# A change to a kernel

A Trainium2 kernel in Tile. Each change is traced through the code before it is run; then its result is given, and at the end why.

## The inputs

From the reference program:

~~~python
D_MODEL = 1024
BATCH = 1
SEQ = 256
DEPTH = 1
HEAD_DIM = 64
N_HEADS_MOBA = 8
N_HEADS_SB = 8
W_MOBA = N_HEADS_MOBA * HEAD_DIM
W_SB = N_HEADS_SB * HEAD_DIM
MOBA_BLOCK = 256
MOBA_TOPK = 3
Q_CHUNK = 128
PEER_HEADS = 8
PEER_NKEYS = 128
PEER_N_EXPERTS = PEER_NKEYS * PEER_NKEYS
PEER_QDIM = 256
PEER_HALF = PEER_QDIM // 2
PEER_TOPK = 16
PEER_TOK_CHUNK = 128
RMS_EPS = 1e-6
IN_SPLITS = [W_MOBA, W_MOBA, W_MOBA, W_SB, W_SB, W_SB, D_MODEL, D_MODEL]
IN_WIDTH = sum(IN_SPLITS)
kernel_name = "hybrid_moba_stickbreak_peer_block"
_drawn_inputs = setup_inputs
def setup_inputs(seed: int = 0) -> dict:
    key = jax.random.key(seed)
    ks = jax.random.split(key, 12)
    f32 = jnp.float32
    x = jax.random.normal(ks[0], (BATCH, SEQ, D_MODEL), f32)
    norm1_g = 1.0 + 0.01 * jax.random.normal(ks[1], (DEPTH, D_MODEL), f32)
    w_in = jax.random.normal(ks[2], (DEPTH, D_MODEL, IN_WIDTH), f32) * D_MODEL ** -0.5
    w_out_moba = jax.random.normal(ks[3], (DEPTH, W_MOBA, D_MODEL), f32) * W_MOBA ** -0.5
    w_out_sb = jax.random.normal(ks[4], (DEPTH, W_SB, D_MODEL), f32) * W_SB ** -0.5
    w_mix_out = jax.random.normal(ks[5], (DEPTH, D_MODEL, D_MODEL), f32) * D_MODEL ** -0.5
    norm2_g = 1.0 + 0.01 * jax.random.normal(ks[6], (DEPTH, D_MODEL), f32)
    peer_w_q = jax.random.normal(ks[7], (DEPTH, D_MODEL, PEER_HEADS * PEER_QDIM), f32) * D_MODEL ** -0.5
    peer_sub_keys = jax.random.normal(ks[8], (DEPTH, PEER_HEADS, 2, PEER_NKEYS, PEER_HALF), f32) * PEER_HALF ** -0.5
    peer_u = jax.random.normal(ks[9], (DEPTH, PEER_N_EXPERTS, D_MODEL), f32) * D_MODEL ** -0.5
    peer_v = jax.random.normal(ks[10], (DEPTH, PEER_N_EXPERTS, D_MODEL), f32) * PEER_HEADS ** -0.5
    final_norm_g = 1.0 + 0.01 * jax.random.normal(ks[11], (D_MODEL,), f32)
    return {"x": x, "norm1_g": norm1_g, "w_in": w_in, "w_out_moba": w_out_moba,
            "w_out_sb": w_out_sb, "w_mix_out": w_mix_out, "norm2_g": norm2_g,
            "peer_w_q": peer_w_q, "peer_sub_keys": peer_sub_keys, "peer_u": peer_u,
            "peer_v": peer_v, "final_norm_g": final_norm_g}
def setup_inputs(seed=0):
    import zlib
    import numpy as np
    out = dict(_drawn_inputs(seed))
    spreads = {}
    factors = {'norm1_g': 4.177, 'norm2_g': 17.073, 'final_norm_g': 32.009}
    for name, (base, spread) in spreads.items():
        noise = np.random.default_rng([zlib.crc32(name.encode()), seed]).standard_normal(out[name].shape)
        drawn = base * np.exp(spread * noise) if base else spread * noise
        out[name] = __import__('jax').numpy.asarray(drawn.astype(out[name].dtype))
    for name, factor in factors.items():
        out[name] = (out[name] * factor).astype(out[name].dtype)
    return out
~~~

## The kernel

This version passes the check below.

~~~python
from contextlib import ExitStack
import numpy as np
import concourse.bass as bass
import concourse.tile as tile
from concourse import mybir
from concourse._compat import with_exitstack
F32 = mybir.dt.float32
F32R = mybir.dt.float32r
BF = mybir.dt.bfloat16
U32 = mybir.dt.uint32
AF = mybir.ActivationFunctionType
ALU = mybir.AluOpType
AX = mybir.AxisListType
PSUM = bass.MemoryType.PSUM
D = 1024
T = 256
P = 128
NH = 8
EPS = 1e-6
NEG = -1.0e30
NB = 128
LAST = 3
WARM = 8
TOPK_RATE = 1.1
A_ACT = 2
PT = 128
SYNC = mybir.DependencyInfo(mybir.DependencyClass.Sync, mybir.DependencyReason.DATA)
TC_ARGS = dict(schedule_with_timeline_sim=True)
@with_exitstack
def block_kernel(ctx: ExitStack, tc, x, gt, gf_row, wf, skt, ut, v, consts, out):
    nc = tc.nc
    nc.scalar.preload_act_table_set("natural_log_exp_and_others")
    cp = ctx.enter_context(tc.tile_pool(name="const", bufs=1))
    rawp = ctx.enter_context(tc.tile_pool(name="raw", bufs=4))
    splp = ctx.enter_context(tc.tile_pool(name="split", bufs=2))
    psm = ctx.enter_context(tc.tile_pool(name="psm", bufs=4, space=PSUM))
    scp_stack = ctx.enter_context(ExitStack())
    scp = scp_stack.enter_context(tc.tile_pool(name="scores", bufs=1, side="right"))
    ident = cp.tile([P, P], F32, name="ident")
    iota = cp.tile([P, P], F32, name="iota")
    h = cp.tile([P, 2, D], F32, name="h")
    xh = cp.tile([P, 8, T], F32R, name="xh")
    xl = cp.tile([P, 8, T], F32R, name="xl")
    st = cp.tile([P, 32], F32, name="st")
    pcol = cp.tile([P, 1], F32, name="pcol")
    dp = ctx.enter_context(tc.tile_pool(name="dram", bufs=1, space=bass.MemoryType.DRAM))
    gd = dp.tile([P * NB * P, 1], F32, name="gd")
    gd3 = gd.rearrange("(j i t) c -> j (i t c)", j=P, i=NB)
    sc = [scp.tile([P, 16, P], F32, name=f"sc{tt}") for tt in range(2)]
    gts = cp.tile([P, 2, 8], F32, name="gts")
    nc.scalar.dma_start(gts, gt)
    nc.gpsimd.memset(ident, 0.0)
    nc.gpsimd.affine_select(ident, ident, pattern=[[-1, P]], compare_op=ALU.not_equal, fill=1.0, base=0,
                            channel_multiplier=1)
    def load_x(queue, c0, c1):
        for tt in range(2):
            queue.dma_start(h[:, tt, c0 * P:c1 * P], x[tt][:, c0 * P:c1 * P])
    load_x(nc.sync, 0, 2)
    load_x(nc.sync, 2, 4)
    fills = []
    fetched = 0
    def fetch(src):
        nonlocal fetched
        fetched += 1
        raw = rawp.tile([P, 1024], F32, name="raw", tag="raw")
        d = nc.sync.dma_start(raw, src)
        if fills and fetched % 2:
            with tc.issue_after(d.ins):
                fills.pop()()
        return raw
    ahead = rawp.tile([P, 2, 512], F32, name="raw", tag="raw")
    nc.scalar.dma_start(ahead[:, 0], wf[0][:, 0:512])
    load_x(nc.sync, 4, 8)
    nc.scalar.dma_start(ahead[:, 1], wf[0][:, 512:1024])
    zero = cp.tile([P, 512], BF, name="zero")
    nc.vector.memset(zero, 0.0)
    wu = psm.tile([P, 512], F32, name="pj", tag="pj")
    for i in range(WARM):
        nc.tensor.matmul(wu, zero[:, :P], zero, start=True, stop=True)
    last_hi = last_lo = None
    def split(src, shape, pool=splp, tag="w"):
        hi = pool.tile(shape, F32R, name=f"{tag}hi", tag=f"{tag}hi")
        nonlocal last_hi
        last_hi = nc.scalar.copy(hi, src)
        lo = pool.tile(shape, F32R, name=f"{tag}lo", tag=f"{tag}lo")
        nonlocal last_lo
        last_lo = nc.vector.tensor_sub(lo, src, hi.bitcast(F32))
        return hi, lo
    def load(src, shape, pool=splp):
        r = raw = fetch(src)
        if len(shape) == 3:
            r = raw.rearrange("p (a b) -> p a b", a=shape[1])
        return split(r, shape, pool)
    def mm3(o, terms, first=True, last=True):
        seq = [(ah, b) for ah, _, bh, bl in terms for b in (bh, bl)] + [(al, bh) for _, al, bh, _ in terms]
        for i, (a, b) in enumerate(seq):
            nc.tensor.matmul(o, a, b, start=first and i == 0, stop=last and i == len(seq) - 1)
    def proj_halves(idx, ah, al):
        ws = [load(wf[idx + i], [P, 8, P]) for i in range(2)]
        pss = [psm.tile([P, 512], F32, name="pj", tag="pj") for _ in range(2)]
        for c0 in (0, 4):
            for (wh, wl), ps in zip(ws, pss):
                mm3(ps[:, :T], [(wh[:, c], wl[:, c], ah[:, c], al[:, c]) for c in range(c0, c0 + 4)],
                    c0 == 0, c0 == 4)
        return [ps[:, :T] for ps in pss]
    def proj_t(idx, ah, al, parts=None):
        wh, wl = parts or load(wf[idx], [P, 8, P])
        ps = psm.tile([P, 512], F32, name="pj", tag="pj")
        mm3(ps[:, :T], [(wh[:, c], wl[:, c], ah[:, c], al[:, c]) for c in range(8)])
        return ps[:, :T]
    def rstd_of(ssq, r, t):
        nc.vector.tensor_scalar(ssq, ssq, 1.0 / D, EPS, op0=ALU.mult, op1=ALU.add)
        nc.scalar.activation(r, ssq, AF.Ln)
        nc.scalar.activation(r, r, AF.Exp, scale=-0.5)
        if r.shape[-1] == 1:
            nc.vector.scalar_tensor_tensor(t, r, ssq, r, op0=ALU.mult, op1=ALU.mult)
        else:
            nc.vector.tensor_mul(t, r, ssq)
            nc.vector.tensor_mul(t, t, r)
        nc.vector.tensor_scalar(t, t, -0.5, 1.5, op0=ALU.mult, op1=ALU.add)
        nc.vector.tensor_mul(r, r, t)
    with ExitStack() as fs:
        fp = fs.enter_context(tc.tile_pool(name="front", bufs=1))
        ap_ = fs.enter_context(tc.tile_pool(name="attn", bufs=3))
        ps2 = fs.enter_context(tc.tile_pool(name="ps2", bufs=2, space=PSUM))
        cst = fp.tile([P, 640], F32, name="cst")
        sks = fp.tile([P, 16, P], F32, name="sks")
        smask, dmask = cst[:, 0:128], cst[:, 128:512]
        negtri = fp.tile([P, P], F32R, name="negtri")
        zfill = fp.tile([P, 1024], F32, name="zfill")
        nc.gpsimd.memset(zfill, 0.0)
        negone = fp.tile([P, P], F32, name="negone")
        nc.gpsimd.memset(negone, -1.0)
        xt = fp.tile([P, 8, T], F32, name="xt")
        def turn(c0, n, oh, ol, tts=(0, 1)):
            dsts = []
            for tt in tts:
                tp = ps2.tile([P, 2, 4, P], F32, name="tp", tag="zz")[:, 0]
                for c in range(4):
                    nc.tensor.transpose(tp[:, c], h[:, tt, (c0 + c) * P:(c0 + c + 1) * P], ident)
                dst = (slice(None), slice(c0, c0 + 4), slice(tt * P, (tt + 1) * P))
                nc.vector.tensor_tensor(xt[dst], tp, gts[:, n, c0:c0 + 4].unsqueeze(2).to_broadcast([P, 4, P]),
                                        op=ALU.mult)
                dsts.append(dst)
            for dst in dsts:
                nc.scalar.copy(oh[dst], xt[dst])
                nc.vector.tensor_sub(ol[dst], xt[dst], oh[dst].bitcast(F32))
        def rows_factors(n, rb):
            o = 10 * n
            ssq = st[:, o:o + 4].rearrange("p (t f) -> p t f", t=2)
            r, t = st[:, o + 4:o + 6], st[:, o + 6:o + 8]
            nc.vector.tensor_add(t, ssq[:, :, 0], ssq[:, :, 1])
            rstd_of(t, r, st[:, o + 8:o + 10])
            ps = ps2.tile([P, 2, 512], F32, name="rb", tag="zz")[:, 0]
            for tt in range(2):
                dg = ap_.tile([P, P], F32, name="dg", tag="dg", bufs=2)
                nc.vector.tensor_scalar(dg, ident, r[:, tt:tt + 1], -1.0, op0=ALU.mult, op1=ALU.mult)
                nc.tensor.matmul(ps[:, tt * P:(tt + 1) * P], negone, dg, start=True, stop=True)
            nc.scalar.copy(rb, ps[:, :T])
            return [r[:, tt:tt + 1] for tt in range(2)]
        def squares(tt, half, n):
            sq = ap_.tile([P, 512], F32, name="sq", tag="pr0", bufs=2)
            o = 10 * n + 2 * tt + half
            return nc.scalar.activation(sq, h[:, tt, half * 512:(half + 1) * 512], AF.Square,
                                        accum_out=st[:, o:o + 1])
        rb1 = fp.tile([P, T], F32, name="rb1")
        with tc.manual_schedule(engines={mybir.EngineType.DVE, mybir.EngineType.Activation, mybir.EngineType.PE}):
            w0h = splp.tile([P, 8, P], F32R, name="whi", tag="whi")
            w0l = splp.tile([P, 8, P], F32R, name="wlo", tag="wlo")
            tps = [ps2.tile([P, 2, 2, T], F32, name="tp", tag="zz")[:, 0] for _ in range(2)]
            ps0 = psm.tile([P, 512], F32, name="pj", tag="pj")
            tps += [psm.tile([P, 2, T], F32, name="pj", tag="pj") for _ in range(2)]
            def turn_two(c):
                tp = tps[c // 2]
                for cc in range(2):
                    for tt in range(2):
                        nc.tensor.transpose(tp[:, cc, tt * P:(tt + 1) * P],
                                            h[:, tt, (c + cc) * P:(c + cc + 1) * P], ident)
                for cc in range(2):
                    nc.scalar.activation(xh[:, c + cc], tp[:, cc], AF.Copy, scale=gts[:, 0, c + cc:c + cc + 1])
                for cc in range(2):
                    nc.vector.scalar_tensor_tensor(xl[:, c + cc], tp[:, cc], gts[:, 0, c + cc:c + cc + 1],
                                                   xh[:, c + cc].bitcast(F32), op0=ALU.mult, op1=ALU.subtract)
            def w0_part(half, rest):
                cs = slice(4 * half, 4 * half + 4)
                w0 = ahead[:, half].rearrange("p (a b) -> p a b", a=4)
                if rest:
                    nc.vector.tensor_sub(w0l[:, cs], w0, w0h[:, cs].bitcast(F32))
                else:
                    nc.scalar.copy(w0h[:, cs], w0)
            def first_products(c, weights_rest):
                for a, b in ([(w0l, xh)] if weights_rest else [(w0h, xh), (w0h, xl)]):
                    nc.tensor.matmul(ps0[:, :T], a[:, c], b[:, c], start=b is xh and c == 0 and not weights_rest,
                                     stop=weights_rest and c == 7)
            turn_two(0)
            w0_part(0, False)
            turn_two(2)
            for c in (0, 1):
                first_products(c, False)
            turn_two(4)
            w0_part(0, True)
            w0_part(1, False)
            for c in (2, 3):
                first_products(c, False)
            turn_two(6)
            w0_part(1, True)
            for c in range(4):
                first_products(c, True)
            for c in range(4, 8):
                first_products(c, False)
            for c in range(4, 8):
                first_products(c, True)
            first = [ps0[:, :T], load(wf[1], [P, 8, P])]
            for tt in range(2):
                squares(tt, 0, 0)
                last = squares(tt, 1, 0)
        with tc.high_priority():
            r1 = rows_factors(0, rb1)
        with tc.issue_after(last.ins):
            nc.scalar.dma_start(cst, consts[:, 256:896])
        nc.scalar.copy(negtri, cst[:, 512:640])
        qk = {}
        vs = {}
        def qk_proj(name, base, scale):
            t = fp.tile([P, 4, T], F32, name=name)
            for m in range(4):
                if base + m == 0:
                    ps = first.pop(0)
                else:
                    ps = proj_t(base + m, xh, xl, first.pop(0) if first else None)
                nc.vector.scalar_tensor_tensor(t[:, m], ps, scale, rb1, op0=ALU.mult, op1=ALU.mult)
            qk[name] = t
        def pair_proj(idx0, ah, al, evac):
            pss = [psm.tile([P, 512], F32, name="pj", tag="pj") for _ in range(2)]
            for j in range(4):
                wh, wl = load(wf[idx0 + j], [P, 2, 512])
                for tt in range(2):
                    s = slice(tt * P, (tt + 1) * P)
                    for k, (a, w) in enumerate(((ah, wh), (al, wh), (ah, wl))):
                        for cc in range(2):
                            c = 2 * j + cc
                            nc.tensor.matmul(pss[tt], a[:, c, s], w[:, cc], start=k == 0 and c == 0,
                                             stop=k == 2 and c == 7)
            for tt in range(2):
                evac(tt, pss[tt])
        def v_proj(name, base):
            t = fp.tile([P, 2, 512], F32, name=name)
            pair_proj(base, xh, xl, lambda tt, ps: nc.scalar.activation(t[:, tt], ps, AF.Copy, scale=r1[tt]))
            vs[name] = t
        last_exp = None
        yh = {}
        yl = {}
        def pv(w, vt, yp, m):
            for s0, n, wc in ((0, 256, 0), (128, 128, 256)):
                for e in range(2):
                    c = (2 * m + e) * 64
                    nc.tensor.matmul(yp[e * 64:e * 64 + 64, s0:256], vt[:, s0 // 128, c:c + 64],
                                     w[:, e, wc:wc + n], start=s0 == 0, stop=s0 > 0)
            return yp
        def y_out(name, m, yp):
            nc.scalar.copy(yh[name][:, m], yp[:, :T])
            nc.vector.tensor_sub(yl[name][:, m], yp[:, :T], yh[name][:, m].bitcast(F32))
        def stick_pair(m):
            q, k, vt = qk["qb"], qk["kb"], vs["vb"]
            zz = ps2.tile([P, 2, 512], F32, name="z", tag="zz")
            z = zz[:, :, :384]
            for e in range(2):
                r = slice(e * 64, e * 64 + 64)
                nc.tensor.matmul(z[:, e, 0:256], k[r, m, 0:128], q[r, m, :],
                                 start=True, stop=False, skip_group_check=True)
            for e in range(2):
                r = slice(e * 64, e * 64 + 64)
                nc.tensor.matmul(z[:, e, 256:384], k[r, m, 128:256], q[r, m, 128:256],
                                 start=False, stop=False, skip_group_check=True)
            for b in (0, 256):
                zd = z[:, :, b:b + P]
                nc.vector.tensor_tensor(zd, zd, smask.unsqueeze(1).to_broadcast([P, 2, P]), op=ALU.add)
            t = ap_.tile([P, 2, 384], F32, name="t", tag="t", bufs=2)
            nc.scalar.activation(t, z, AF.Abs)
            nc.scalar.activation(t, t, AF.Exp, scale=-1.0)
            nc.scalar.activation(t, t, AF.Ln, bias=1.0)
            sp = ap_.tile([P, 2, 384], F32, name="sp", tag="sp", bufs=2)
            nc.vector.scalar_tensor_tensor(sp, z, 0.0, t, op0=ALU.max, op1=ALU.add)
            sph = ap_.tile([P, 2, 384], F32R, name="sph", tag="sph", bufs=1)
            nc.scalar.copy(sph, sp)
            spl = ap_.tile([P, 2, 384], F32R, name="spl", tag="spl", bufs=1)
            nc.vector.tensor_sub(spl, sp, sph.bitcast(F32))
            for e in range(2):
                nc.tensor.matmul(z[:, e, 128:256], negone, sp[:, e, 256:384], start=False, stop=False,
                                 skip_group_check=True)
            for e in range(2):
                nc.tensor.matmul(z[:, e], negtri, sph[:, e], start=False, stop=False, skip_group_check=True)
                nc.tensor.matmul(z[:, e], negtri, spl[:, e], start=False, stop=True, skip_group_check=True)
            w = ap_.tile([P, 2, 384], F32, name="w", tag="w", bufs=2)
            nonlocal last_exp
            last_exp = nc.scalar.activation(w, z, AF.Exp)
            return pv(w, vt, zz[:, 0], m)
        def moba_pair(m):
            q, k, vt = qk["qa"], qk["ka"], vs["va"]
            ss = ps2.tile([P, 2, 512], F32, name="s", tag="zz")
            for n, (qs, ks, o) in enumerate((((128, 256), (0, 256), 128), ((0, 128), (0, 128), 0))):
                for e in range(2):
                    r = slice(e * 64, e * 64 + 64)
                    nc.tensor.matmul(ss[:, e, o:o + ks[1]], q[r, m, qs[0]:qs[1]], k[r, m, 0:ks[1]],
                                     start=True, stop=True)
            s = ap_.tile([P, 2, 384], F32, name="sb", tag="sp", bufs=2)
            for e in range(2):
                nc.vector.scalar_tensor_tensor(s[:, e], dmask, 2.0 ** -(2 * m + e + 1), ss[:, e, :384],
                                               op0=ALU.mult, op1=ALU.add)
            mx = ap_.tile([P, 4, 2], F32, name="mx", tag="mx")
            blocks = (slice(0, 128), slice(128, 384))
            for b, bs in enumerate(blocks):
                nc.vector.tensor_reduce(mx[:, b], s[:, :, bs], AX.X, ALU.max, negate=True)
            p = ap_.tile([P, 2, 384], F32, name="p", tag="t", bufs=2)
            nonlocal last_exp
            for b, bs in enumerate(blocks):
                for e in range(2):
                    last_exp = nc.scalar.activation(p[:, e, bs], s[:, e, bs], AF.Exp, bias=mx[:, b, e:e + 1],
                                                    accum_out=mx[:, 2 + b, e:e + 1])
            nc.vector.reciprocal(mx[:, 2:4], mx[:, 2:4])
            for b, bs in enumerate(blocks):
                for e in range(2):
                    nc.vector.tensor_scalar(p[:, e, bs], p[:, e, bs], mx[:, 2 + b, e:e + 1], None, op0=ALU.mult)
            pt = ps2.tile([P, 2, 512], F32, name="pt", tag="zz")
            for e in range(2):
                for b in range(3):
                    nc.tensor.transpose(pt[:, e, b * P:(b + 1) * P], p[:, e, b * P:(b + 1) * P], ident)
            w = ap_.tile([P, 2, 384], F32, name="w", tag="w", bufs=2)
            nc.vector.tensor_copy(w, pt[:, :, :384])
            return pv(w, vt, pt[:, 0], m)
        def heads(name, fn):
            yh[name] = fp.tile([P, 4, T], F32R, name=f"yh{name}")
            yl[name] = fp.tile([P, 4, T], F32R, name=f"yl{name}")
            for m in range(4):
                y_out(name, m, fn(m))
        qk_proj("qb", 0, 0.125)
        qk_proj("kb", 4, 1.0)
        v_proj("vb", 8)
        heads("b", stick_pair)
        with tc.issue_after(last_exp.ins):
            nc.scalar.dma_start(iota, consts[:, 128:256])
            nc.scalar.dma_start(sks, skt)
            nc.scalar.dma_start(pcol, consts[:, 1152:1153])
            fills.extend(lambda i=i: nc.sync.dma_start(gd3[:, 1024 * i:1024 * (i + 1)], zfill) for i in range(16))
        qk_proj("qa", 12, 0.125)
        qk_proj("ka", 16, 1.0)
        v_proj("va", 20)
        heads("a", moba_pair)
        gate = {}
        gstack = ExitStack()
        gpool = gstack.enter_context(tc.tile_pool(name="gates", bufs=1, side="right"))
        for name, base in (("a", 24), ("b", 32)):
            gtile = gpool.tile([P, 8, T], F32, name=f"gate{name}")
            for m in range(8):
                ps = proj_t(base + m, xh, xl)
                nc.vector.tensor_mul(gtile[:, m], ps, rb1)
            gate[name] = gtile
        mh = fp.tile([P, 8, T], F32R, name="mh")
        ml = fp.tile([P, 8, T], F32R, name="ml")
        for j in range(4):
            prod = []
            for n, name in enumerate(("a", "b")):
                wh, wl = load(wf[40 + 4 * n + j], [P, 4, T])
                ps = psm.tile([P, 512], F32, name="pj", tag="pj")
                for bl in range(2):
                    cs = slice(bl * P, (bl + 1) * P)
                    mm3(ps[:, bl * T:(bl + 1) * T],
                        [(wh[:, c, cs], wl[:, c, cs], yh[name][:, c], yl[name][:, c]) for c in range(4)])
                g = gate[name][:, 2 * j:2 * j + 2]
                with tc.issue_after(last_exp.ins), tc.issue_after(last_hi.ins):
                    sig = nc.scalar.activation(g, g, AF.Sigmoid)
                pr = ap_.tile([P, 512], F32, name="pr", tag=f"pr{n}", bufs=2)
                nc.vector.tensor_mul(pr.rearrange("p (a b) -> p a b", a=2),
                                     gate[name][:, 2 * j:2 * j + 2], ps.rearrange("p (a b) -> p a b", a=2))
                prod.append(pr)
            nc.vector.tensor_add(prod[0], prod[0], prod[1])
            pr3 = prod[0].rearrange("p (a b) -> p a b", a=2)
            dst = (slice(None), slice(2 * j, 2 * j + 2))
            nc.scalar.copy(mh[dst], pr3)
            nc.vector.tensor_sub(ml[dst], pr3, mh[dst].bitcast(F32))
        with tc.issue_after(sig.ins):
            nc.scalar.preload_act_table_set("natural_log_exp_and_others")
        gstack.close()
        upool = fs.enter_context(tc.tile_pool(name="un", bufs=1, side="right"))
        uh = upool.tile([P, 8, T], F32R, name="uh")
        ul = upool.tile([P, 8, T], F32R, name="ul")
        rb2 = fp.tile([P, T], F32, name="rb2")
        for half in range(2):
            hs = slice(half * 512, (half + 1) * 512)
            def residual(tt, ps):
                nc.vector.tensor_add(h[:, tt, hs], h[:, tt, hs], ps)
                turn(4 * half, 1, uh, ul, (tt,))
            pair_proj(48 + 4 * half, mh, ml, residual)
            for tt in range(2):
                squares(tt, half, 1)
        with tc.high_priority():
            rows_factors(1, rb2)
        early = proj_halves(56, uh, ul)
        for m0 in range(0, 16, 4):
            sp2 = ps2.tile([P, 2, 4, P], F32, name="sps", tag="zz")
            sps = [sp2[:, tt] for tt in range(2)]
            qts = []
            for mm in range(4):
                m = m0 + mm
                ps = early.pop(0) if early else proj_t(56 + m, uh, ul)
                if mm % 2 == 0:
                    qt2 = ap_.tile([P, 512], F32, name="qt", tag=f"pr{mm // 2}", bufs=2)
                qt = qt2[:, mm % 2 * T:(mm % 2 + 1) * T]
                nc.vector.tensor_mul(qt, ps, rb2)
                qts.append(qt)
            for mm, qt in enumerate(qts):
                for tt in range(2):
                    nc.tensor.matmul(sps[tt][:, mm], qt[:, tt * P:(tt + 1) * P], sks[:, m0 + mm],
                                     start=True, stop=True)
            for tt in range(2):
                nc.scalar.copy(sc[tt][:, m0:m0 + 4], sps[tt])
            if m0 == 0:
                for c0 in range(0, 8, 2):
                    cs2 = slice(c0, c0 + 2)
                    nc.vector.tensor_mul(xt[:, cs2], xt[:, cs2], rb2.unsqueeze(1).to_broadcast([P, 2, T]))
                    nc.scalar.copy(xh[:, cs2], xt[:, cs2])
                    nc.vector.tensor_sub(xl[:, cs2], xt[:, cs2], xh[:, cs2].bitcast(F32))
    assert not fills
    wp = ctx.enter_context(tc.tile_pool(name="wbig", bufs=1))
    W = wp.tile([P, NB, T], F32, name="W")
    xsp = gqp = None
    scattered = []
    with ExitStack() as us:
        if True:
            up = us.enter_context(tc.tile_pool(name="upool", bufs=1))
            psg = us.enter_context(tc.tile_pool(name="psg", bufs=3, space=PSUM))
            pst = us.enter_context(tc.tile_pool(name="pst", bufs=1, space=PSUM))
            iT = up.tile([P, PT], F32, name="iT")
            niT = up.tile([P, PT], F32, name="niT")
            jT = up.tile([P, PT], F32, name="jT")
            gT = up.tile([P, PT], F32, name="gT")
            gS = up.tile([P, P], F32, name="gS")
            iS = up.tile([P, P], U32, name="iS")
            rows16 = up.tile([P, 16, 16], BF, name="rows16")
            r16 = W[:, 94:96, 128:256]
            nc.scalar.dma_start(r16, consts[:, 896:1152].rearrange("p (a b) -> p a b", a=2))
            nc.vector.tensor_copy(rows16.rearrange("p a b -> p (a b)").rearrange("p (a b) -> p a b", a=2), r16)
            def row(r, dt=F32, n=P):
                a = W[:, r, 128:128 + n]
                return a if dt == F32 else a.bitcast(dt)
            def best16(rows, cost):
                for n in range(2):
                    k = slice(8 * n, 8 * n + 8)
                    for vals, pos, src in rows:
                        nc.vector.max(vals[:, k], src)
                    for vals, pos, src in rows:
                        nc.vector.max_index(pos[:, k], vals[:, k], src)
                    if n == 0:
                        for vals, pos, src in rows:
                            nc.vector.match_replace(src, vals[:, k], src, -3.4e38)
                        yield 6 * cost
                yield 4 * cost
            def scatter():
                before = []
                for hd in range(NH):
                    now = []
                    for k in range(16 * hd, 16 * hd + 16):
                        d = nc.gpsimd.indirect_dma_start(gd[:, :], bass.IndirectOffsetOnAxis(ap=iS[:, k:k + 1], axis=0),
                                                         gS[:, k:k + 1], None, compute_op=ALU.add)
                        if now:
                            tc.declare_no_dep(d.ins, group=f"head{hd}", reason="the 16 places of a head differ")
                        for q in before:
                            tc.add_manual_dep(d.ins, q, SYNC, reason="places of the head before")
                        tc.add_to_no_dep_group(f"head{hd}", d.ins)
                        now.append(d.ins.name)
                    before = now
                scattered.extend(before)
            def topk_steps():
                sv = W[:, 64:66, 128:256]
                si = W[:, 66:68, 128:256].bitcast(U32)
                sx = [W[:, 96 + 8 * pp:104 + 8 * pp, 128:256].bitcast(BF) for pp in range(2)]
                cs, cpos = row(70), row(71, U32)
                cd = W[:, 72:80, 128:194]
                ge, sm = row(80), row(81, n=NH)
                rr, yy, yz, ab = row(82, U32), row(83, U32), row(84, U32), row(85, BF)[:, 0:P]
                eq = W[:, 86:94, 128:256].bitcast(BF)
                eq4 = eq.rearrange("p h (c k) -> p h c k", c=16)
                h4 = lambda t: t.rearrange("p (h k) -> p h k", h=NH)
                for tt in (1, 0):
                    for hd in range(NH):
                        k16 = slice(hd * 16, (hd + 1) * 16)
                        yield from best16([(sv[:, pp, k16], si[:, pp, k16], sc[tt][:, 2 * hd + pp])
                                           for pp in range(2)], 0.205)
                    sv4 = sv.rearrange("p c (h k) -> p c h k", h=NH)
                    for off, a0, na, wd in ((0, 0, 1, 16), (16, 1, 2, 8), (32, 3, 4, 4), (48, 7, 9, 2)):
                        nc.vector.tensor_tensor(
                            cd[:, :, off:off + na * wd].rearrange("p h (a b) -> p h a b", a=na),
                            sv4[:, 0, :, a0:a0 + na].unsqueeze(3).to_broadcast([P, NH, na, wd]),
                            sv4[:, 1, :, 0:wd].unsqueeze(2).to_broadcast([P, NH, na, wd]), op=ALU.add)
                    yield 1.0
                    for h0 in range(0, NH, 2):
                        k16 = [slice(hd * 16, (hd + 1) * 16) for hd in (h0, h0 + 1)]
                        pp, hh = h0 // 4, 4 * (h0 // 2 % 2)
                        nc.scalar.copy(sx[pp][:, hh:hh + 4].rearrange("p h (c k) -> p h c k", c=16),
                                       h4(si[:, pp])[:, hh:hh + 4].unsqueeze(3).to_broadcast([P, 4, 16, 16]))
                        yield from best16([(cs[:, k], cpos[:, k], cd[:, h0 + n]) for n, k in enumerate(k16)], 0.14)
                    cs3, ge3 = h4(cs), h4(ge)
                    nc.vector.tensor_tensor(ge3, cs3, cs3[:, :, 0:1].to_broadcast([P, NH, 16]), op=ALU.subtract)
                    nc.scalar.activation(ge, ge, AF.Exp)
                    nc.vector.tensor_scalar(rr, cpos, 4, None, op0=ALU.logical_shift_right)
                    nc.vector.tensor_scalar(yy, cpos, 15, 16, op0=ALU.bitwise_and, op1=ALU.bitwise_or)
                    nc.vector.tensor_tensor(yy, yy, rr, op=ALU.logical_shift_left)
                    yield 0.7
                    nc.vector.tensor_reduce(sm, ge3, AX.X, ALU.add)
                    nc.vector.reciprocal(sm, sm)
                    nc.vector.tensor_tensor(ge3, ge3, sm.unsqueeze(2).to_broadcast([P, NH, 16]), op=ALU.mult)
                    yield 0.5
                    res = [ge]
                    for pp in range(2):
                        if pp == 0:
                            nc.vector.tensor_scalar(yz, yy, 4, None, op0=ALU.logical_shift_right)
                            nc.vector.tensor_scalar(ab, yz, -1.0, None, op0=ALU.add)
                        else:
                            nc.vector.tensor_scalar(yz, yy, 15, None, op0=ALU.bitwise_and)
                            nc.vector.tensor_tensor(yz, yz, rr, op=ALU.logical_shift_right)
                            nc.vector.tensor_copy(ab, yz)
                        nc.vector.tensor_tensor(eq4, h4(ab).unsqueeze(2).to_broadcast([P, NH, 16, 16]),
                                                rows16.unsqueeze(1).to_broadcast([P, NH, 16, 16]), op=ALU.is_equal)
                        yield 1.6
                        nc.vector.tensor_tensor(eq, eq, sx[pp], op=ALU.mult)
                        yield 1.1
                        o = row(68 + pp)
                        for n in (8, 4, 2):
                            nc.vector.tensor_tensor(eq4[:, :, 0:n], eq4[:, :, 0:n], eq4[:, :, n:2 * n], op=ALU.add)
                        nc.vector.tensor_tensor(h4(o), eq4[:, :, 0], eq4[:, :, 1], op=ALU.add)
                        res.append(o)
                        yield 1.4
                    if tt == 1:
                        nc.vector.tensor_copy(gS, ge)
                        nc.vector.scalar_tensor_tensor(res[0], res[2], float(P), res[1], op0=ALU.mult, op1=ALU.add)
                        nc.vector.tensor_scalar(iS, res[0], float(P), pcol, op0=ALU.mult, op1=ALU.add)
                        scatter()
                        yield 1.0
                        continue
                    for r, dst in zip(res, (gT, iT, jT)):
                        tp = pst.tile([P, 4, P], F32, name="tpk", tag="tp")
                        nc.tensor.transpose(tp[:, 0], r, ident)
                        nc.scalar.copy(dst, tp[:, 0])
                        if dst is iT:
                            nc.scalar.mul(niT, tp[:, 0], -1.0)
                    yield 0.0
            def g_build(g):
                gp = psg.tile([P, 4, P], F32, name="gp", tag="gp")
                A = abp.tile([P, 4, P], F32, name="A", tag="A")
                B = abp.tile([P, 4, P], F32, name="B", tag="B")
                for q in range(4):
                    t = 4 * g + q
                    if q < A_ACT:
                        nc.scalar.activation(A[:, q], iota, AF.Abs, bias=niT[:, t:t + 1])
                    else:
                        nc.vector.tensor_scalar(A[:, q], iota, iT[:, t:t + 1], None, op0=ALU.is_equal)
                    nc.vector.tensor_scalar(B[:, q], iota, jT[:, t:t + 1], gT[:, t:t + 1],
                                            op0=ALU.is_equal, op1=ALU.mult)
                nc.scalar.activation(A[:, 0:A_ACT], A[:, 0:A_ACT], AF.Relu, bias=1.0, scale=-1.0)
                for q in range(4):
                    nc.tensor.matmul(gp[:, q], B[:, q], A[:, q], start=True, stop=True)
                return gp.rearrange("p t i -> p i t")
            def g_use(g, gv, n):
                ts_ = slice(4 * g, 4 * g + 4)
                nc.vector.tensor_tensor(W[:, :n, ts_], W[:, :n, ts_], gv[:, :n], op=ALU.mult)
                if n < NB:
                    nc.scalar.copy(W[:, n:, ts_], gv[:, n:])
            def late(b, ge, nd):
                nc.vector.tensor_tensor(W[:, b, :nd], W[:, b, :nd], ge[:, :nd], op=ALU.mult)
            abp = None
            items = topk_steps()
            spent = 0.0
            built = used = 0
            pend = []
            with tc.manual_schedule(engines={mybir.EngineType.DVE}):
                nxt = load(ut[0], [P, 8, P])
                for b in range(NB):
                    u_h, u_l = nxt
                    ps = psm.tile([P, 512], F32, name="pj", tag="pj")
                    mm3(ps[:, :T], [(u_h[:, c], u_l[:, c], xh[:, c], xl[:, c]) for c in range(8)])
                    if b + 1 < NB:
                        nxt = load(ut[b + 1], [P, 8, P])
                    todo, pend = pend, []
                    for f in todo:
                        f(b)
                    nd = 4 * used
                    if True:
                        gl = nc.scalar.activation(W[:, b, nd:T], ps[:, nd:T], AF.Gelu)
                    if nd > 0:
                        ge = abp.tile([P, T], F32, name="gel", tag="gel")
                        gl = nc.scalar.activation(ge[:, :nd], ps[:, :nd], AF.Gelu)
                        pend.append(lambda n, b=b, ge=ge, nd=nd: late(b, ge, nd))
                    if items is not None:
                        while spent < TOPK_RATE * (b + 1):
                            c = next(items, None)
                            if c is None:
                                items = None
                                first = b + 1
                                scp_stack.close()
                                xsp = ctx.enter_context(tc.tile_pool(name="xsplit", bufs=2, side="right"))
                                gqp = ctx.enter_context(tc.tile_pool(name="gq", bufs=2, side="right"))
                                abp = us.enter_context(tc.tile_pool(name="ab", bufs=2, side="right"))
                                break
                            spent += c
                    elif built < PT // 4 and built * (NB - 3 - first) <= (b - first) * (PT // 4):
                        gv = g_build(built)
                        def use(n, g=built, gv=gv):
                            nonlocal used
                            g_use(g, gv, n)
                            used = g + 1
                        pend.append(use)
                        built += 1
                for f in pend:
                    f(NB)
            assert built == used == PT // 4
            with tc.issue_after(gl.ins):
                nc.scalar.preload_act_table_set("natural_log_exp_and_others")
    with tc.tile_pool(name="vpool", bufs=1) as vp, tc.tile_pool(name="psv", bufs=1, space=PSUM) as psv:
        gf = vp.tile([P, D], F32, name="gf")
        nc.scalar.dma_start(gf, gf_row.partition_broadcast(P))
        gq = [None]
        def weigh(b):
            if b % 2 == 0:
                gq[0] = gqp.tile([P, 2, P], F32, name="gq", tag="gq")
                ld = nc.gpsimd.dma_start(gq[0], gd3[:, b * P:(b + 2) * P].rearrange("j (i t) -> j i t", i=2))
                for q in scattered:
                    tc.add_manual_dep(ld.ins, q, SYNC, reason="all weights are in their places")
            with tc.issue_after(last_lo.ins):
                nc.vector.tensor_mul(W[:, b, PT:], W[:, b, PT:], gq[0][:, b % 2])
        acc = [[psv.tile([P, 512], F32, name=f"acc{tt}{hf}") for hf in range(2)] for tt in range(2)]
        def products(b, tt, hf, parts, order):
            v_h, v_l, w_h, w_l = parts
            s = slice(tt * P, (tt + 1) * P)
            hs = slice(hf * 512, (hf + 1) * 512)
            lhs, rhs = ((w_h, v_h), (w_l, v_h), (w_h, v_l))[order]
            nc.tensor.matmul(acc[tt][hf], lhs[:, s], rhs[:, hs], start=order == 0 and b == 0,
                             stop=order == 2 and b == NB - 1)
        def finish(tt):
            o = rawp.tile([P, D], F32, name="o", tag="raw")
            q = 20 + 4 * tt
            for hf in range(2):
                hs = slice(hf * 512, (hf + 1) * 512)
                nc.vector.tensor_add(h[:, tt, hs], h[:, tt, hs], acc[tt][hf])
                nc.scalar.activation(o[:, hs], h[:, tt, hs], AF.Square, accum_out=st[:, q + hf:q + hf + 1])
            ha, hb, r = h[:, tt, :512], h[:, tt, 512:], st[:, q + 2:q + 3]
            nc.vector.tensor_mul(ha, ha, gf[:, :512])
            nc.vector.tensor_add(st[:, q:q + 1], st[:, q:q + 1], st[:, q + 1:q + 2])
            rstd_of(st[:, q:q + 1], r, st[:, q + 3:q + 4])
            nc.scalar.activation(o[:, :512], ha, AF.Copy, scale=r)
            nc.vector.scalar_tensor_tensor(o[:, 512:], hb, r, gf[:, 512:], op0=ALU.mult, op1=ALU.mult)
            nc.scalar.dma_start(out[tt][:, :512], o[:, :512])
            nc.sync.dma_start(out[tt][:, 512:], o[:, 512:])
        kept = []
        for b in range(NB):
            last = b >= NB - LAST + 2
            weigh(b)
            parts = (*load(v[b], [P, D], vp if last else splp), *split(W[:, b], [P, T], vp if last else xsp, "x"))
            if b < NB - LAST:
                for tt in range(2):
                    for order in range(3):
                        for hf in range(2):
                            products(b, tt, hf, parts, order)
            else:
                kept.append((b, parts))
        for tt in range(2):
            for hf in range(2):
                for b, parts in kept:
                    for order in range(3):
                        products(b, tt, hf, parts, order)
            finish(tt)
def _consts():
    a = np.arange(P)
    strict = np.where(a[:, None] < a[None, :], 0.0, NEG)
    dm = np.zeros((P, 384))
    dist = np.where(a[None, :] <= a[:, None], a[None, :] - a[:, None], NEG)
    dm[:, 0:128] = dist
    dm[:, 128:256] = a[None, :] - a[:, None] - 128
    dm[:, 256:384] = dist
    negtri = np.where(a[:, None] >= a[None, :], -1.0, 0.0)
    rows16 = np.repeat(np.arange(16), 16)
    return np.concatenate([np.eye(P), np.tile(a, (P, 1)), strict, dm, negtri, np.tile(rows16, (P, 1)), a[:, None]],
                          axis=1).astype(np.float32)
def _layout(inp):
    f = {k: np.asarray(a) for k, a in inp.items()}
    w = f["w_in"][0]
    def cols(wm):
        n = wm.shape[1] // P
        return wm.reshape(8, P, n, P).transpose(2, 1, 0, 3).reshape(n, P, 1024)
    def halves(wm):
        return wm.reshape(4, 2, P, 512).transpose(0, 2, 1, 3).reshape(4, P, 1024)
    def outs(wm):
        return wm.reshape(4, P, 4, 256).transpose(2, 1, 0, 3).reshape(4, P, 1024)
    qa, ka, va, qb, kb, vb = (w[:, i * 512:(i + 1) * 512] for i in range(6))
    wm = f["w_mix_out"][0]
    wf = np.concatenate([
        cols(qb), cols(kb), halves(vb), cols(qa), cols(ka), halves(va),
        cols(w[:, 3072:4096]), cols(w[:, 4096:5120]),
        outs(f["w_out_moba"][0]), outs(f["w_out_sb"][0]),
        halves(wm[:, :512]), halves(wm[:, 512:]), cols(f["peer_w_q"][0])], axis=0)
    return {
        "x": f["x"].reshape(2, P, D),
        "gt": np.stack([f["norm1_g"][0].reshape(8, P), f["norm2_g"][0].reshape(8, P)]).transpose(2, 0, 1),
        "gf": f["final_norm_g"].reshape(1, D),
        "wf": wf,
        "skt": f["peer_sub_keys"][0].reshape(16, P, P).transpose(2, 0, 1),
        "ut": f["peer_u"][0].reshape(NB, P, 8, P).transpose(0, 3, 2, 1).reshape(NB, P, 1024),
        "v": f["peer_v"][0].reshape(NB, P, D),
        "consts": _consts(),
    }
def kernel(**inputs):
    import concourse.bacc as _bacc
    from concourse.bass_utils import run_bass_kernel_spmd as _run
    nc = _bacc.Bacc("TRN2", target_bir_lowering=False, num_devices=1)
    arrays, args = {}, []
    for name, a in _layout(inputs).items():
        a = np.ascontiguousarray(a)
        arrays[f"in_{name}_dram"] = a
        args.append(nc.dram_tensor(f"in_{name}_dram", a.shape, mybir.dt.from_np(a.dtype), kind="ExternalInput").ap())
    args.append(nc.dram_tensor("out_0_dram", (2, P, D), F32, kind="ExternalOutput").ap())
    with tile.TileContext(nc, **TC_ARGS) as tc:
        block_kernel(tc, *args)
    r = _run(nc, [arrays], core_ids=[0])
    return r.results[0]["out_0_dram"].reshape(1, T, D)
~~~

## The check

Each version is built for the chip and then run in the instruction-level simulator with its race detector on. The run must end, and the outputs must be finite and agree with the reference within bounds. A version can fail by a data race, a semaphore race, a deadlock, NaN or inf, wrong values, a read of memory that it has not written, or a refusal by the build. The simulator fills memory that was never written with NaN and refuses most reads of bytes that still belong to an earlier tile. Tile gives a tile its slot at its first write; tiles of one tag take their slots in the order in which the code first writes them, while other ready work may be reordered; a deadlock over slots is found when the kernel is built.

## Change 1, to the kernel above

~~~diff
--- before.py
+++ after.py
@@ -214,8 +214,8 @@
             for tt in range(2):
                 squares(tt, 0, 0)
                 last = squares(tt, 1, 0)
-        with tc.high_priority():
             r1 = rows_factors(0, rb1)
+            first.append(load(wf[2], [P, 8, P]))
         with tc.issue_after(last.ins):
             nc.scalar.dma_start(cst, consts[:, 256:896])
         nc.scalar.copy(negtri, cst[:, 512:640])
~~~

### Trace

1. The diff has one hunk, with two edits. Edit (a) removes `with tc.high_priority():`, so `r1 = rows_factors(0, rb1)` becomes part of the body of `with tc.manual_schedule(engines={DVE, Activation, PE})`. It touches `st` columns 0..9, PSUM tag "zz" (pool ps2, bufs=2), tag "dg" (bufs=2) and `rb1`. Edit (b) adds `first.append(load(wf[2], [P, 8, P]))` in that body. It touches tag "raw" (4 slots), tags "whi"/"wlo" (2 slots each), the list `first`, `fetched`, `last_hi` and `last_lo`.

2. Indentation and names. The body of the manual block sits at 12 spaces, and so does the kept `r1 = ...` line. `rb1 = fp.tile(...)` and `rows_factors` come before the block, and `first` is assigned a few lines above the append. `r1` stays a function-level name, which `v_proj` reads as `scale=r1[tt]`. No name is missing.

3. Does `qk_proj` consume the longer list with the right indices? For "qb" base is 0. At m=0, `first.pop(0)` gives `ps0[:, :T]`. At m=1 the list holds two pairs, and the pop gives the wf[1] split. At m=2, `first.pop(0) if first else None` gives the wf[2] split, and base+m is 2. At m=3 the list is empty, so `parts or load(wf[3])` loads. For "kb" at base 4 the list is empty throughout. Each weight meets its own index, and wf[2] is not loaded twice.

4. Fetch parity. The `fetched` sequence was wf[1]=1, wf[2]=2, wf[3]=3, and it remains so, because only the place of the second fetch moved. `fills` is empty at that time. The later pops, and with them `assert not fills`, see the same counts.

5. Slots of "whi"/"wlo" under fixed engine order. First writes run w0h/w0l in slot 0, wf[1] in slot 1, and wf[2] back in slot 0. Slot 0 is free once the readers of w0h and w0l finish. Those are the DVE `tensor_sub(w0l...)` and the PE `first_products` calls, the last being `first_products(c, True)` for c=4..7. All are traced before the added load. So the ACT copy of wf[2] waits on earlier DVE and PE work, and that work needs nothing from a later ACT instruction. The next pair, wf[3], needs slot 1, which the m=1 product releases. That product needs only wf[1], xh, xl and a pj bank. No cycle forms.

6. Raw slots. `ahead` takes one, wf[1] the second and wf[2] the third of four. The sync DMA has a fresh slot, and the ACT copy then waits on data that does not depend on it.

7. PSUM. "zz" has two slots, held by tps[0] and tps[1]. The "rb" tile is the third and reuses the slot of tps[0]. Its accessors are the transposes, ACT Copy and DVE scalar_tensor_tensor of `turn_two(0)`, all earlier in the fixed order. The "pj" tiles number four (wu, ps0, tps[2], tps[3]) for four slots, and the edit adds none; the m=1 tile reuses the slot of wu. Banks total 4 + 2*2 = 8, unchanged.

8. Can the fixed order in `rows_factors` block itself? The engines alternate as follows: ACT squares (four, on "pr0" with two slots, each released by an earlier ACT instruction); DVE add and scale of `t`; ACT Ln, Exp; DVE multiplies ending in `r`; DVE dg for tt=0; PE matmul into columns 0..127; dg and matmul for tt=1; ACT copy to rb1. Every producer is traced before its consumer, so each engine in program order gives an acyclic graph. Two "dg" tiles fit two slots. The `negone` memset is on GpSimd, which the manual block does not hold, and it precedes. `ident` is older still.

9. Are reads of `st` covered? `squares` writes columns 0,1 and 2,3 through `accum_out` at o = 2*tt + half. `rows_factors` reads 0..3 and writes 4..9. All four squares are traced first, and Tile's access tracking puts semaphores on those edges, same-engine ones included. The DVE warning about a stale [P,1] statistic read without a semaphore concerns hand-made code, and no wait was removed here.

10. What follows the block. `with tc.issue_after(last.ins)` adds an edge from the `cst` DMA on the ACT queue to the final square. That instruction is still earlier, with the Ln/Exp, the rb1 copy and the wf[2] copy between, so the edge points backward. `last_hi` and `last_lo` are overwritten by many later splits before their first use. `scalar.copy`, Square, Ln and Exp are the functions run before, so no new operand kind appears.

11. Arithmetic. rb1, r1 and the three-term products keep their operands and start/stop flags; only timing and priority move. Lost priority delays, but loses no dependence.

12. Weighing. Nothing found fails. The riskiest new access is the write of wf[2]'s high and low parts over the w0h/w0l slot inside a fixed engine order. It is closed because the last `first_products(c, True)` loop is traced before the added `load`. The forecast is a pass.

Verdict before the run: it passes the check (chance of passing: 93 in 100).

### Result

The version passed the check.

## Why change 1 passed

A near version read memory that it had not written, or went out of bounds:

~~~text
RuntimeError: Attempt to read data for sbuf tensor st_76 (id: 11) accessed memory that's partially uninitialized
~~~

From that version to this one:

~~~diff
--- before.py
+++ after.py
@@ -215,5 +215,5 @@
                 squares(tt, 0, 0)
                 last = squares(tt, 1, 0)
-                r1 = rows_factors(0, rb1)
+            r1 = rows_factors(0, rb1)
             first.append(load(wf[2], [P, 8, P]))
         with tc.issue_after(last.ins):
~~~

`rows_factors(0, rb1)` takes `ssq = st[:, o:o + 4]` with o = 0 and adds `ssq[:, :, 0]` and `ssq[:, :, 1]`. It therefore reads columns 0 to 3 of `st`. These columns are written only by the `accum_out` of `squares`, at `o = 10 * n + 2 * tt + half`: 0 and 1 for tt = 0, 2 and 3 for tt = 1.

In this version `r1 = rows_factors(0, rb1)` stands at the level of `for tt in range(2):`, after that loop, so all four sums exist in the traced program before the read. Being inside `tc.manual_schedule` does not weaken this, since Tile still tracks the dependencies.

The near version put the same line inside the loop. Its first call, at tt = 0, reads columns 2 and 3 before any instruction has written them. The message names `st_76` as "partially uninitialized". It does not name the instruction, but that first call's `tensor_add` is likely the reader, and the one line that differs is this call's indentation.

The rule comes from the checker: unwritten memory is filled with NaN and most reads of it are refused. Dependency tracking cannot order a read after a write that the code places later.

The early split of wf[2] holds too: its list entry is popped at m = 2, and slot 0 of "whi"/"wlo" was last read by the earlier `first_products` calls.

The trace in hindsight. The forecast was right. Step 9 decided it: it derived the columns from `2*tt + half` and stated that all four squares are traced before the read. Step 2 placed the call at 12 spaces, which is what puts it outside the loop. The recount agrees: columns 0..3 read and 4..9 written, "rb" the third "zz" tile, four "pj" tiles before m = 1, wf[2] the third raw tile. The pass settles, in the simulator, the doubts about the fixed order, slot reuse and the longer `first` list. Step 12 named the slot reuse as the riskiest access, whereas the near version failed at the `st` read that step 9 had closed. Behaviour on the chip is not run.

To carry over. When a call that combines per-iteration partial results is moved next to the loop that writes them, list the columns it reads and check by indentation that every iteration's write is traced first.
